# A change to a kernel

A Trainium2 kernel in raw Bass. Each change is traced through the code before it is run; then its result is given, and at the end why.

## The inputs

From the reference program:

~~~python
D_MODEL = 1024
BATCH = 1
SEQ = 512
DEPTH = 1
HG_HEADS = 4
HG_DIM = 128
HG_WIDTH = HG_HEADS * HG_DIM
HG_CHUNK = 64
AT_HEADS = 8
AT_KV_GROUPS = 2
AT_HEAD_DIM = 64
AT_WIDTH = AT_HEADS * AT_HEAD_DIM
AT_KV_WIDTH = AT_KV_GROUPS * AT_HEAD_DIM
Q_LORA = 256
IDX_HEADS = 8
IDX_DIM = 64
TOPK_MAX = 256
Q_BLOCK = 128
REL_BUCKETS = 32
REL_MAX_DIST = 128
D_FF = 4 * D_MODEL
EPS = 1e-6
IN_WIDTHS = (HG_WIDTH, HG_WIDTH, HG_WIDTH, HG_WIDTH,
             Q_LORA, AT_KV_WIDTH, AT_KV_WIDTH,
             IDX_DIM, IDX_HEADS,
             D_MODEL, D_MODEL)
IN_COLS = sum(IN_WIDTHS)
kernel_name = "hybrid_hgrn2_dsa_gated_block"
_drawn_inputs = setup_inputs
def setup_inputs(seed: int = 0) -> dict:
    key = jax.random.key(seed)
    ks = jax.random.split(key, 20)
    f32 = jnp.float32
    def w(k, shape, fan_in):
        return jax.random.normal(k, shape, f32) * (fan_in ** -0.5)
    def gain(k, shape):
        return 1.0 + 0.02 * jax.random.normal(k, shape, f32)
    return {
        "x": jax.random.normal(ks[0], (BATCH, SEQ, D_MODEL), f32),
        "attn_norm_g": gain(ks[1], (DEPTH, D_MODEL)),
        "w_in": w(ks[2], (DEPTH, D_MODEL, IN_COLS), D_MODEL),
        "hgrn_lb_logits": jax.random.normal(ks[3], (DEPTH + 1, HG_WIDTH), f32),
        "hgrn_norm_g": gain(ks[4], (DEPTH, HG_WIDTH)),
        "w_up_hgrn": w(ks[5], (DEPTH, HG_WIDTH, D_MODEL), HG_WIDTH),
        "q_norm_g": gain(ks[6], (DEPTH, Q_LORA)),
        "w_uq": w(ks[7], (DEPTH, Q_LORA, AT_WIDTH), Q_LORA),
        "w_iq": w(ks[8], (DEPTH, Q_LORA, IDX_HEADS * IDX_DIM), Q_LORA),
        "idx_k_norm_g": gain(ks[9], (DEPTH, IDX_DIM)),
        "idx_k_norm_b": 0.02 * jax.random.normal(ks[10], (DEPTH, IDX_DIM), f32),
        "rel_bias": 0.5 * jax.random.normal(ks[11], (REL_BUCKETS, AT_HEADS), f32),
        "w_up_attn": w(ks[12], (DEPTH, AT_WIDTH, D_MODEL), AT_WIDTH),
        "w_o": w(ks[13], (DEPTH, D_MODEL, D_MODEL), D_MODEL),
        "mlp_norm_g": gain(ks[14], (DEPTH, D_MODEL)),
        "w_mlp_in": w(ks[15], (DEPTH, D_MODEL, D_FF), D_MODEL),
        "w_mlp_out": w(ks[16], (DEPTH, D_FF, D_MODEL), D_FF),
        "final_norm_g": gain(ks[17], (D_MODEL,)),
    }
def setup_inputs(seed=0):
    import zlib
    import numpy as np
    out = dict(_drawn_inputs(seed))
    spreads = {}
    factors = {'hgrn_norm_g': 8.0,
     'q_norm_g': 6.429,
     'idx_k_norm_g': 6.682,
     'idx_k_norm_b': 7.197,
     'mlp_norm_g': 3.286,
     'final_norm_g': 2.863}
    for name, (base, spread) in spreads.items():
        noise = np.random.default_rng([zlib.crc32(name.encode()), seed]).standard_normal(out[name].shape)
        drawn = base * np.exp(spread * noise) if base else spread * noise
        out[name] = __import__('jax').numpy.asarray(drawn.astype(out[name].dtype))
    for name, factor in factors.items():
        out[name] = (out[name] * factor).astype(out[name].dtype)
    return out
~~~

## The kernel

This version passes the check below. Parts that the changes do not touch are left out, as marked.

~~~python
from contextlib import ExitStack
import numpy as np
import concourse.bass as bass
from concourse import mybir
F32 = mybir.dt.float32
F32R = mybir.dt.float32r
I32 = mybir.dt.int32
ALU = mybir.AluOpType
ACT = mybir.ActivationFunctionType
AX = mybir.AxisListType
P = 128
T = 512
D = 1024
NT = T // P
# ... lines 15 to 17 left out
C = P
LEVELS = 7
AH, DH = 8, 64
GR = 2
QL = 256
IH = 8
TOPK = 128
# ... lines 25 to 27 left out
NEG = -1.0e30
FILL = -3.0e38
TAKEN = -3.4e38
SLAB = 1024
# ... lines 32 to 38 stand in the diff
FB = 512
NFB = F // FB
PER_FB = 8
NSLAB = NPLAN + NFB * PER_FB
AT_SLAB = {k: n for n, k in reversed(list(enumerate(PLAN)))}
K_IDENT, K_MASK, K_RESET, K_CAUSAL = 0, P, P + LEVELS * 64, P + LEVELS * 64 + T
# ... lines 45 to 52 left out
def build(nc, x, slabs, vecs, consts, onehot, rel_bias, final_g, out):
    with ExitStack() as ctx:
        at = [0]
        base = 16512
        def place(name, off_kb, cols, dt=F32, rows=P):
            return nc.alloc_sbuf_tensor_at(name, [rows, cols], dt, offset=base + int(off_kb * 1024))
# ... lines 59 to 86 left out
        cql = place("cql", 149, 2 * T, F32R)
        kd = place("kd", 88, NT * GR * P)
        ikn = place("ikn", 92, NT * P)
# ... lines 90 to 98 stand in the diff
        hO = place("hO", 113, NT * HGW)
        oah = place("oah", 153, HG * T, F32R)
        oal = place("oal", 161, HG * T, F32R)
        bt = place("bt", 129, AH * WIN)
# ... lines 103 to 106 left out
        et = [place(f"et{i}", 177 + 2 * i, T) for i in range(2)]
# ... lines 108 to 135 left out
        nmx, esum = small[:, 104:136], small[:, 136:168]
# ... lines 137 to 140 left out
        resum = small[:, 224:226]
# ... lines 142 to 148 left out
        bank = [ctx.enter_context(nc.psum_tensor(f"bank{b}", [P, 512], F32)) for b in range(8)]
        scratch = nc.dram_tensor("bias_rows", [AH, BT_LEN], F32).ap()
# ... lines 151 to 153 left out
        full = [sem(f"full{b}") for b in range(8)]
        free = [sem(f"free{b}") for b in range(8)]
        const_in, fg_in, y_in, out_done = sem("const_in"), sem("fg_in"), sem("y_in"), sem("out_done")
        ident_in, vec_in = sem("ident_in"), sem("vec_in")
        x_in = [sem(f"x_in{t}") for t in range(NT)]
        names = ("sq_done rs_done xn_done hTh_done cqn_done kd_done stat_done mv_done ikn_done wix_done "
# ... lines 160 to 166 stand in the diff
        side = {n: [] for n in range(NPLAN)}
        uses = [0] * 8
        def take(b):
            uses[b] += 1
            return b, uses[b] - 1
        tiles = {}
        for n, (kind, j) in enumerate(PLAN):
# ... lines 174 to 180 stand in the diff
                tiles[n] = [None]
            elif kind in ("iq", "uq"):
# ... lines 183 to 192 stand in the diff
                    proj_use[b] += 1
                    r += 1
        for n in range(NPLAN):
# ... lines 196 to 202 stand in the diff
        def nextb():
            b = SIDEB[rot[0] % 4]
            rot[0] += 1
            return take(b)
        n_c0, n_c1, n_hf, n_iq, n_uq = (AT_SLAB[k, 0] for k in ("c0", "c1", "hf", "iq", "uq"))
        n_hq, n_hi, n_hg, n_ga, n_ua, n_gb, n_ub, n_wo = (
            AT_SLAB[k, 0] for k in ("hq", "hi", "hg", "ga", "ua", "gb", "ub", "wo"))
        units = [(i, h) for i in range(NT) for h in range(AH)]
        NU = len(units)
        idx_units = [(i, h) for i in (1, 2, 3) for h in range(IH)]
        rounds = TOPK // 8
        def spread(steps, first, last):
            span = last - first + 1
            for q, s in enumerate(steps):
                side[first + q * span // len(steps)].append(s)
        def file(n, *steps):
            side[n].extend(steps)
        file(n_hf + 2, ("bias_rows",))
        file(n_hq, ("log", 0), ("log", 1))
        file(n_hq + 1, ("log", 2), ("log", 3))
        file(n_hq + 2, ("diff", 0))
        file(n_hq + 3, ("diff", 1))
        n_lv = n_hq + 4
        for l in range(LEVELS):
            file(n_lv + l, ("mul", l))
            if 2 <= l + 1 < LEVELS:
                file(n_lv + l, ("diff", l + 1))
            if l:
                file(n_lv + l, ("put", l - 1))
        L_DIAG = 2
        file(n_lv + L_DIAG, ("diag",))
        file(n_lv + L_DIAG + 1, ("dput",))
        n_de = n_lv + LEVELS
# ... lines 236 to 245 stand in the diff
                file(n_ch + c, ("kT", c))
# ... lines 247 to 267 stand in the diff
        top_at, n_top = {}, 0
# ... lines 269 to 279 stand in the diff
                    for i in s[1]:
                        top_at[i, s[2]] = n_top
                        n_top += 1
        N_TOP = n_top
        mlp_bank = [(b, PRO + proj_use[b] if b < 4 else uses[b]) for b in range(8)]
        assert len({PRO + v for v in proj_use}) == 1
        MLP_K = [4, 0, 5, 6, 7, 1, 2, 3]
        MB = PRO + proj_use[0] + 1
        MB2 = [uses[4 + t] + 1 for t in range(NT)]
        by_count, seen = {}, 0
        for n, (kind, j) in enumerate(PLAN):
            if kind in ("c0", "hi", "hg", "wo") and j % 4 != 3:
# ... lines 292 to 294 left out
        def used_up(n):
            if n in by_count:
                return slab_used, by_count[n]
            b, u = c1_bank if tiles[n] == "side" else tiles[n][-1]
            return full[b], u + 1
# ... lines 300 to 365 left out
        ob3 = ob[:, :].rearrange("p (t c) -> p t c", t=NT)
# ... lines 367 to 376 left out
        def _(sp):
# ... lines 378 to 397 left out
            for n in range(SLOTS, NPLAN):
                load(n)
                if n == n_hf + 8:
                    for b, u in BK["bias_rows",]:
                        sp.wait_ge(free[b], u + 1)
                    sp.dma_start(scratch, rbias[:, :]).then_inc(S["scr_done"], 16)
            sp.wait_ge(S["mxl_done"], KD_)
# ... lines 405 to 408 left out
            sp.wait_ge(full[b], u + 1)
# ... lines 410 to 417 left out
            for q, (t, c) in enumerate(parts_out):
                sp.wait_ge(S["fin_done"], q + 1)
# ... lines 420 to 422 left out
        def _(pool):
# ... lines 424 to 428 left out
            def rsqrt_mean(dst, src, n, width):
                chain(pool.tensor_scalar(dst, src, 1.0 / width, EPS, ALU.mult, ALU.add))
                return pool.tensor_tensor(dst, dst, mhalf[:, 0:n], ALU.pow)
            chain(pool.memset(mhalf, -0.5))
            pool.memset(hA[:, :], 0.0).then_inc(S["a_zero"], 1)
            for t in range(NT):
# ... lines 435 to 446 stand in the diff
                if s[0] == "index":
                    _, u, i, h = s
                    if h == IH - 1:
                        pool.wait_ge(S["acc_done"], u + 1)
# ... lines 451 to 457 left out
                if s[0] == "attn" and s[1] < NU:
                    u = s[1]
                    i, h = units[u]
                    if u == 0:
                        b, n_ = BK["flip", AH // 2 - 1][0]
                        pool.wait_ge(free[b], n_ + 1)
                        b, n_ = BK["out", NT - 1][0]
                        pool.wait_ge(full[b], n_ + 1)
# ... lines 466 to 480 left out
            pool.wait_ge(full[b], u + 1)
# ... lines 482 to 485 left out
            pool.tensor_tensor(r2y, rsy, rsy, ALU.mult).then_inc(S["ry_done"], 1)
# ... lines 487 to 492 left out
        def _(act):
            def hi(n):
# ... lines 495 to 499 left out
            def wait_full(bu):
                act.wait_ge(full[bu[0]], bu[1] + 1)
# ... lines 502 to 512 left out
            for k in range(KD_):
                act.wait_ge(full[k], 1)
# ... lines 515 to 523 left out
            def evict(n):
# ... lines 525 to 534 left out
                if kind == "c1":
                    b, u = c1_bank
                    wait_full(c1_bank)
                    act.activation(ikT[:, :], bank[b][0:DH + IH, :], ACT.Copy).then_inc(free[b], 1)
                if kind == "hf":
                    b, u = tiles[n][0]
                    wait_full((b, u))
                    act.activation(hF[:, j * T:(j + 1) * T], bank[b][:, :], ACT.Sigmoid).then_inc(free[b], 1)
                if kind in ("iq", "uq"):
# ... lines 544 to 551 stand in the diff
                                           scale=scale).then_inc(S[signal], 1)
                if kind == "hq":
                    b, u = tiles[n][0]
                    wait_full((b, u))
                    act.activation(hQ[:, j * T:(j + 1) * T], bank[b][:, :], ACT.Copy).then_inc(free[b], 1)
                if kind == "hi" and j == 3:
                    for t, (b, u) in enumerate(tiles[n]):
                        wait_full((b, u))
                        act.activation(hV3[:, t, :], bank[b][:, :], ACT.Copy).then_inc(free[b], 1)
                if kind == "hg" and j == 3:
                    for t, (b, u) in enumerate(tiles[n]):
                        wait_full((b, u))
                        act.activation(hSG3[:, t, :], bank[b][:, :], ACT.Tanh, scale=0.5).then_inc(S["th_done"], 1)
                if kind == "ga":
                    b, u = tiles[n][0]
                    wait_full((b, u))
                    if j == 0:
                        act.wait_ge(S["acc_done"], len(idx_units))
                        act.wait_ge(S["scr_done"], 16)
# ... lines 571 to 575 left out
                if kind == "ub":
                    for q, (b, u) in enumerate(tiles[n]):
                        m = 2 * j + q
                        act.wait_ge(S["mix_done"], m + 1)
                        act.activation(mxh3[:, m, :], tha3[:, m, :], ACT.Copy).then_inc(S["mxh_done"], 1)
                    if j == 3:
                        act.dma_start(y3[:, :, :], x.rearrange("b (t p) d -> p (b t) d", p=P)).then_inc(y_in, 16)
            def do_side(s):
                k = s[0]
                if k == "ikT":
                    b, u = BK[s][0]
                    wait_full((b, u))
                    act.activation(iks[:, :], bank[b][:, 0:NT * (DH + IH)], ACT.Copy).then_inc(free[b], 1)
                if k == "cqT":
                    for q in range(2):
                        copy_out(cqh3[:, q, :], BK[s][q], "cqh_done", scale=vec[:, V_Q + q:V_Q + q + 1])
                if k == "kdT":
# ... lines 593 to 598 left out
                    act.activation(ikh[:, :], ikd[:, :], ACT.Copy).then_inc(S["ikh_done"], 1)
                if k == "index":
                    _, u, i, h = s
# ... lines 602 to 608 stand in the diff
                                   scale=DH ** -0.5).then_inc(free[b], 1)
                if k == "log":
                    j = s[1]
# ... lines 612 to 639 left out
                if k == "bt":
                    wait_full(BK["out", NT - 1][0])
                    act.wait_ge(S["scr_done"], 16)
                    src = bass.AP(tensor=scratch.tensor, offset=0, ap=[[1, P], [BT_LEN, AH], [1, WIN]])
# ... lines 644 to 655 left out
                if k == "attn":
                    u = s[1]
                    bq, btp, bv = BK[s]
                    if btp is not None:
                        v = u - 2
# ... lines 661 to 667 stand in the diff
                        i, h = units[u]
                        act.wait_ge(free[bq[0]], bq[1] + 1)
                        w = W_of(i)
                        act.activation(tt[u % 3][:, 0:w], tt[u % 3][:, 0:w], ACT.Exp, scale=-1.0,
                                       bias=nmx[:, u:u + 1], accum_out=esum[:, u:u + 1]).then_inc(S["e_done"], 1)
                if k == "obT":
                    for q in range(4):
                        copy_out(obh3[:, q, :], BK[s][q], "obh_done")
# ... lines 676 to 681 left out
            for n in range(NPLAN):
                hi(n + AHEAD)
                if n in EARLY:
                    evict(n)
                for s in side[n]:
                    do_side(s)
                if n not in EARLY:
# ... lines 689 to 705 left out
            def relu(m, it):
                act.wait_ge(full[m], in_use(m, it) + 1)
                act.activation(rt[m % 2][:, :], bank[m][:, :], ACT.Relu).then_inc(free[m], 1)
                act.wait_ge(free[m], in_use(m, it) + 1)
                act.activation(hv3[:, m, :], rt[m % 2][:, :], ACT.Square).then_inc(S["hv_done"], 1)
# ... lines 711 to 713 left out
            def block_(it):
                act.wait_ge(full[7], it + MB2[3])
# ... lines 716 to 770 left out
        def _(dve):
            def lo(n):
                s = n % SLOTS
                dve.wait_ge(hi_done, n + 1)
                dve.tensor_tensor(wlo[s][:, :], raw[s][:, :], whi[s][:, :].bitcast(F32),
                                  ALU.subtract).then_inc(lo_done, 1)
            def wait_full(bu):
                dve.wait_ge(full[bu[0]], bu[1] + 1)
            for t in range(NT):
                dve.wait_ge(S["rs_done"], t + 1)
                dve.tensor_scalar(xs3[:, t, :], xs3[:, t, :], rsx[:, t:t + 1], None,
                                  ALU.mult).then_inc(S["xn_done"], 1)
            lo(0)
            dve.wait_ge(vec_in, 16)
            dve.tensor_tensor(lbd, vec[:, V_LB0:V_LB0 + 4], vec[:, V_LB1:V_LB1 + 4],
                              ALU.subtract).then_inc(S["lbd_done"], 1)
            dve.tensor_scalar(ghg, vec[:, V_HG:V_HG + 4], 0.5, None, ALU.mult).then_inc(S["ghg_done"], 1)
            def lo_scaled(dst, bu, scale, hi_ap, hi_sem, val):
                dve.wait_ge(S[hi_sem], val)
                dve.scalar_tensor_tensor(out=dst, in0=bank[bu[0]][:, :], scalar=scale, in1=hi_ap.bitcast(F32),
                                         op0=ALU.mult, op1=ALU.subtract).then_inc(free[bu[0]], 1)
# ... lines 792 to 795 left out
            dve.tensor_scalar(oml, lb, -1.0, 1.0, ALU.mult, ALU.add).then_inc(S["lb_done"], 1)
            lo(2)
            def evict(n):
                kind, j = PLAN[n]
                if kind == "hf":
# ... lines 801 to 804 left out
                    dve.tensor_scalar(f, f, oml[:, j:j + 1], lb[:, j:j + 1], ALU.mult, ALU.add).then_inc(S["f_done"], 1)
                    dve.wait_ge(S["f_done"], j + 1)
                    dve.tensor_scalar(k, f, -1.0, 1.0, ALU.mult, ALU.add).then_inc(S["k_done"], 1)
# ... lines 808 to 817 stand in the diff
                            ins = dve.scalar_tensor_tensor(out=dst[h][rows_lo(h), :], in0=bank[b][rows_hi(h), 0:w],
                                                           scalar=scale, in1=dst[h][rows_hi(h), :].bitcast(F32),
                                                           op0=ALU.mult, op1=ALU.subtract)
                        ins.then_inc(free[b], 1)
                if kind == "hg" and j == 3:
                    for t, (b, u) in enumerate(tiles[n]):
                        dve.wait_ge(S["th_done"], t + 1)
                        dve.scalar_tensor_tensor(out=hSG3[:, t, :], in0=hSG3[:, t, :], scalar=1.0, in1=bank[b][:, :],
                                                 op0=ALU.add, op1=ALU.mult).then_inc(free[b], 1)
                if kind == "ua":
                    for q, (b, u) in enumerate(tiles[n]):
                        m = 2 * j + q
                        wait_full((b, u))
                        gb, gu = tiles[n_ga + m][0]
                        dve.wait_ge(free[gb], gu + 1)
                        dve.scalar_tensor_tensor(out=tha3[:, m, :], in0=tha3[:, m, :], scalar=1.0, in1=bank[b][:, :],
                                                 op0=ALU.add, op1=ALU.mult).then_inc(free[b], 1)
                if kind == "ub":
                    for q, (b, u) in enumerate(tiles[n]):
# ... lines 837 to 840 left out
                        dve.scalar_tensor_tensor(out=thb3[:, m, :], in0=thb3[:, m, :], scalar=1.0, in1=bank[b][:, :],
                                                 op0=ALU.add, op1=ALU.mult).then_inc(free[b], 1)
                    for q, (b, u) in enumerate(tiles[n]):
                        m = 2 * j + q
                        dve.wait_ge(free[b], u + 1)
                        dve.tensor_tensor(tha3[:, m, :], tha3[:, m, :], thb3[:, m, :], ALU.add).then_inc(S["mix_done"], 1)
                    for q in range(2):
                        m = 2 * j + q
                        dve.wait_ge(S["mxh_done"], m + 1)
                        dve.tensor_tensor(mxl3[:, m, :], tha3[:, m, :], mxh3[:, m, :].bitcast(F32),
                                          ALU.subtract).then_inc(S["mxl_done"], 1)
                if kind == "wo" and j % 4 == 3:
# ... lines 853 to 855 left out
                    for t, (b, u) in enumerate(tiles[n]):
                        wait_full((b, u))
                        yy = y3[:, t, half * 512:(half + 1) * 512]
                        dve.scalar_tensor_tensor(out=yy, in0=bank[b][:, :], scalar=0.5, in1=yy,
                                                 op0=ALU.mult, op1=ALU.add).then_inc(free[b], 1)
            def do_side(s):
                k = s[0]
                if k == "bias_rows":
# ... lines 864 to 874 stand in the diff
                                      IH ** -0.5, None, ALU.mult).then_inc(S["wix_done"], 1)
                    for t in range(NT):
                        dve.bn_stats(bst[:, 6 * t:6 * t + 6], iks3[:, t, 0:DH]).then_inc(S["stat_done"], 1)
# ... lines 878 to 881 left out
                    for t in range(NT):
                        dve.tensor_scalar(ikn4[:, t], iks3[:, t, 0:DH].unsqueeze(1).to_broadcast([P, 2, DH]),
                                          mv[:, 2 * t:2 * t + 1], rik[:, t:t + 1], ALU.subtract,
                                          ALU.mult).then_inc(S["ikn_done"], 1)
                if k == "cqT":
                    for q in range(2):
                        lo_scaled(cql3[:, q, :], BK[s][q], vec[:, V_Q + q:V_Q + q + 1], cqh3[:, q, :], "cqh_done", q + 1)
                if k == "kdT":
                    for g in range(GR):
                        b, u = BK[s][g]
                        dve.wait_ge(S["kdh_done"], g + 1)
                        dve.tensor_tensor(kdl3[:, g, :], bank[b][:, :], kdh3[:, g, :].bitcast(F32),
                                          ALU.subtract).then_inc(free[b], 1)
                    b, u = BK[s][2]
# ... lines 896 to 901 stand in the diff
                    dve.wait_ge(free[b], n_ + 1)
                    w = wix[:, i * IH + h:i * IH + h + 1]
                    r_ = rel[u % 2][:, 0:W_of(i)]
                    if h == 0:
                        dve.tensor_scalar(sc_of(i), r_, w, None, ALU.mult).then_inc(S["acc_done"], 1)
                    else:
                        dve.wait_ge(S["acc_done"], u)
                        dve.scalar_tensor_tensor(out=sc_of(i), in0=r_, scalar=w, in1=sc_of(i), op0=ALU.mult,
                                                 op1=ALU.add).then_inc(S["acc_done"], 1)
                if k == "top":
                    _, tiles_, r_ = s
                    for i in tiles_:
                        if r_ == 0:
                            dve.wait_ge(S["causal_done"], i)
                        else:
                            dve.wait_ge(S["rep_done"], top_at[i, r_ - 1] + 1)
                        dve.max(mx8[:, 8 * (i - 1):8 * i], sc_of(i)).then_inc(S["max_done"], 1)
                    for i in tiles_:
                        dve.wait_ge(S["max_done"], top_at[i, r_] + 1)
                        dve.match_replace(sc_of(i), mx8[:, 8 * (i - 1):8 * i], sc_of(i), TAKEN).then_inc(S["rep_done"], 1)
                if k == "mask":
# ... lines 923 to 925 left out
                    else:
                        dve.wait_ge(S["rep_done"], top_at[i, rounds - 1] + 1)
                        dve.tensor_scalar(sc_of(i), sc_of(i), (FILL + TAKEN) / 2, NEG, ALU.is_gt,
                                          ALU.mult).then_inc(S["am_done"], 1)
                if k == "log":
# ... lines 931 to 934 left out
                    dve.tensor_tensor_scan(f, reset, f, 0.0, ALU.mult, ALU.add).then_inc(S["scan_done"], 1)
                if k == "diff":
                    l = s[1]
                    B, H = 2 << l, 1 << l
# ... lines 939 to 944 left out
                    dve.tensor_tensor(xx[:, :, H:B], f[:, :, H:B], mid, ALU.subtract).then_inc(S["diff_done"], 1)
                    dve.tensor_tensor(xx[:, :, 0:H], mid, f[:, :, 0:H], ALU.subtract).then_inc(S["diff_done"], 1)
                if k == "mul":
                    l = s[1]
                    B, H = 2 << l, 1 << l
# ... lines 950 to 959 left out
                if k == "put":
                    l = s[1]
                    B, H = 2 << l, 1 << l
                    if l == 0:
                        dve.wait_ge(S["a_zero"], 1)
                    mask = cst[:, K_MASK + 64 * l:K_MASK + 64 * l + 64].rearrange("p (n h) -> p n h", h=H)
                    mask = mask.unsqueeze(1).to_broadcast([P, 8, C // B, H]).bitcast(I32)
# ... lines 967 to 975 left out
                if k == "dput":
                    mask = ident.unsqueeze(1).to_broadcast([P, 4, C]).bitcast(I32)
# ... lines 978 to 983 left out
                if k == "decay_k":
                    wait_full(BK["mul", LEVELS - 2][1])
                    dve.tensor_tensor(hX[1][:, :].rearrange("p (u t) -> p u t", t=C),
                                      hf_u[:, :, C - 1:C].to_broadcast([P, 16, C]), hf_u[:, :, :],
                                      ALU.subtract).then_inc(S["d1_done"], 1)
                if k == "use_k":
# ... lines 990 to 992 left out
                    dve.tensor_tensor(hK[:, :], hK[:, :], hX[1][:, :], ALU.mult).then_inc(S["kk_done"], 1)
                if k == "use_q":
                    dve.wait_ge(S["d0_done"], 1)
                    dve.tensor_tensor(hQ[:, :], hQ[:, :], hX[0][:, :], ALU.mult).then_inc(S["qd_done"], 1)
                if k == "state":
# ... lines 998 to 1000 left out
                    for h in range(HG):
# ... lines 1002 to 1005 left out
                        else:
                            b, u = BK["out", c][0]
                            dve.wait_ge(full[b], u + 1)
# ... lines 1009 to 1012 left out
                if k == "on":
                    c = s[1]
                    dve.wait_ge(S["ro_done"], c + 1)
                    b, u = tiles[n_hg + 3][c]
                    dve.wait_ge(free[b], u + 1)
                    for h in range(HG):
                        o = hO3[:, c, h * P:(h + 1) * P]
                        dve.scalar_tensor_tensor(out=o, in0=o, scalar=rso[:, 4 * c + h:4 * c + h + 1],
                                                 in1=hSG3[:, c, h * P:(h + 1) * P], op0=ALU.mult,
                                                 op1=ALU.mult).then_inc(S["on_done"], 1)
# ... lines 1023 to 1025 left out
                if k == "attn":
                    u = s[1]
                    bq, btp, bv = BK[s]
                    if u < NU:
                        i, h = units[u]
                        w = W_of(i)
                        wait_full(bq)
                        dve.wait_ge(S["bm_done"], u + 1)
                        if u >= 3:
# ... lines 1035 to 1051 stand in the diff
                        dve.wait_ge(S["obh_done"], q + 1)
                        dve.tensor_tensor(obl3[:, q, :], bank[b][:, :], obh3[:, q, :].bitcast(F32),
                                          ALU.subtract).then_inc(free[b], 1)
            for n in range(NPLAN):
                first = [s for s in side[n] if s[0] in ("mul", "put")]
# ... lines 1057 to 1059 left out
                if n in EARLY:
                    evict(n)
                for s in side[n]:
                    if s not in first:
                        do_side(s)
                if n not in EARLY:
                    evict(n)
            for q, k in enumerate(MLP_K):
                lo_scaled(hTl3[:, k, :], mlp_bank[k], vec[:, V_MLP + k:V_MLP + k + 1], hTh3[:, k, :], "hTh_done",
                          KD_ + q + 1)
            def final(t):
                dve.wait_ge(S["rf_done"], t + 1)
                for c in OUT_PARTS[t]:
                    dve.scalar_tensor_tensor(out=ys3[:, t, c], in0=y3[:, t, c], scalar=rsf[:, t:t + 1], in1=fg[:, c],
                                             op0=ALU.mult, op1=ALU.mult).then_inc(S["fin_done"], 1)
            def lo_op(q, src, it):
                s = (NPLAN + q) % SLOTS
                dve.wait_ge(hi_done, it * WPB + (NPLAN + q + 1))
                dve.tensor_tensor(wlo[s][:, :], src[:, :], whi[s][:, :].bitcast(F32), ALU.subtract).then_inc(lo_done, 1)
# ... lines 1079 to 1082 left out
            def w_sum(out_, a_, b_, after, it):
                if after:
                    dve.wait_ge(S["wt_done"], it * 4 + after)
                dve.tensor_tensor(out_[:, :], a_[:, :], b_[:, :], ALU.subtract).then_inc(S["wt_done"], 1)
            def arrived(k, it):
                dve.wait_ge(br_in[k], it * 16 + 16)
            def s_sum(out_, a_, b_, op, it, hv_count=0, after=0):
                if hv_count:
                    dve.wait_ge(S["hv_done"], it * 4 + hv_count)
# ... lines 1092 to 1094 left out
            def a_lo(k, it):
                dve.wait_ge(S["ah_done"], it * 7 + (k + 1))
                dve.tensor_tensor(two(al[k]), a_src[k], two(ah[k]).bitcast(F32), ALU.subtract).then_inc(S["al_done"], 1)
# ... lines 1098 to 1206 left out
        def _(pe):
            def wait_free(bu):
                if bu[1]:
                    pe.wait_ge(free[bu[0]], bu[1])
# ... lines 1211 to 1284 left out
            def do_side(s):
# ... lines 1286 to 1309 left out
                if k == "index":
                    _, u, i, h = s
                    b, n_ = BK[s][0]
                    if u == 0:
# ... lines 1314 to 1316 left out
                        pe.wait_ge(S["ikl_done"], 1)
# ... lines 1318 to 1320 left out
                    pe.matmul(bank[b][:, 0:W_of(i)], q_, ikl[:, 0:W_of(i)], start=False, stop=True).then_inc(full[b], 1)
                if k == "mul":
                    l = s[1]
                    B, H = 2 << l, 1 << l
                    pe.wait_ge(S["xm_done"], 2 * (l + 1))
                    xu = hX[l % 2][:, :].rearrange("p (u t) -> p u t", t=C)
                    for q, bu in enumerate(BK[s]):
# ... lines 1328 to 1333 left out
                        ins.then_inc(full[bu[0]], 1)
                if k == "diag":
                    for q, bu in enumerate(BK[s]):
# ... lines 1337 to 1341 left out
                        ins.then_inc(full[bu[0]], 1)
                if k == "kT":
                    c = s[1]
                    if c == 0:
                        pe.wait_ge(S["kk_done"], 1)
                    transposes(BK[s][0], [hk_u[:, h * NT + c, :] for h in range(HG)])
                if k == "state":
                    c = s[1]
                    bs = BK[s][0]
# ... lines 1351 to 1357 stand in the diff
                        ins = pe.matmul(bank[bs[0]][:, h * P:(h + 1) * P], hKT[:, h * P:(h + 1) * P],
                                        hV3[:, c, h * P:(h + 1) * P], start=True, stop=True)
                    ins.then_inc(full[bs[0]], 1)
                if k == "out":
# ... lines 1362 to 1377 left out
                    ins.then_inc(full[bo[0]], 1)
# ... lines 1379 to 1382 left out
                if k == "flip":
# ... lines 1384 to 1387 left out
                    pe.matmul(bank[b][:, :], flip, bt[:, 512 * h:512 * h + 512], start=True, stop=True).then_inc(full[b], 1)
                if k == "attn":
                    u = s[1]
                    bq, btp, bv = BK[s]
                    if u < NU:
                        i, h = units[u]
                        if u == 0:
                            for q in range(4):
                                b_, u_ = tiles[n_uq][q]
                                pe.wait_ge(free[b_], u_ + 1)
                            for q in range(GR):
                                b_, u_ = BK["kdT",][q]
# ... lines 1400 to 1403 left out
                        pe.matmul(bank[bq[0]][:, 0:w], q_, kdl3[:, h // 4, 0:w], start=False,
                                  stop=True).then_inc(full[bq[0]], 1)
                    if btp is not None:
                        v = u - 2
                        i, h = units[v]
                        pe.wait_ge(S["e_done"], v + 1)
                        transposes(btp, [tt[v % 3][:, q * P:(q + 1) * P] for q in range(i + 1)])
                    if bv is not None:
                        v = u - 3
# ... lines 1413 to 1425 stand in the diff
                        transposes(BK[s][q], [ob3[:, t, q * P:(q + 1) * P] for t in range(NT)])
            for n in range(NPLAN):
                mms(n)
                for s in side[n]:
# ... lines 1430 to 1432 left out
            for t in range(NT):
                b, u = tiles[n_wo + 7][t]
                pe.wait_ge(free[b], u + 1)
                for k in MLP_K[0:5]:
                    ins = pe.transpose(bank[k][:, t * P:(t + 1) * P], y3[:, t, k * P:(k + 1) * P], ident)
                    if t == NT - 1:
                        ins.then_inc(full[k], 1)
            for k in MLP_K[5:8]:
                transposes(mlp_bank[k], [y3[:, t, k * P:(k + 1) * P] for t in range(NT)])
            def hidden(m, it):
# ... lines 1443 to 1451 left out
                ins.then_inc(full[m], 1)
            def block_(it, begin=False, end=False):
                for m in range(4):
                    hidden(m, it)
                for p in range(len(PRODUCTS)):
# ... lines 1457 to 1461 left out
                    for q in range(2):
# ... lines 1463 to 1471 left out
                        ins.then_inc(full[b], 1)
# ... lines 1473 to 1517 left out
def kernel(x, attn_norm_g, w_in, hgrn_lb_logits, hgrn_norm_g, w_up_hgrn, q_norm_g, w_uq, w_iq, idx_k_norm_g,
# ... lines 1519 to 1531 left out
    uq, iq = np.asarray(w_uq)[0], np.asarray(w_iq)[0]
# ... lines 1533 to 1536 left out
    for kind, j in PLAN:
        if kind in by_token:
            parts.append(wi[2 * P * j:2 * P * (j + 1), by_token[kind]:by_token[kind] + 512])
        elif kind in by_feature:
# ... lines 1541 to 1543 left out
        elif kind in ("iq", "uq"):
            parts.append(iq if kind == "iq" else uq)
        elif kind in ("ua", "ub"):
# ... lines 1547 to 1568 left out
~~~

## The check

Each version is built for the chip and then run in the instruction-level simulator with its race detector on. The run must end, and the outputs must be finite and agree with the reference within bounds. A version can fail by a data race, a semaphore race, a deadlock, NaN or inf, wrong values, a read of memory that it has not written, or a refusal by the build. The simulator fills memory that was never written with NaN and refuses most reads of bytes that still belong to an earlier tile.

## Change 1, to the kernel above

~~~diff
--- before.py
+++ after.py
@@ -32,7 +32,7 @@
 SLOTS = 4
 AHEAD = 3
 PLAN = ([("hf", j) for j in range(4)] + [("hq", j) for j in range(4)] + [("c0", j) for j in range(4)]
-        + [("c1", 0)] + [("hi", j) for j in range(4)] + [("iq", 0)]
+        + [("c1", 0)] + [("hi", 0), ("hi", 1), ("iq", 0), ("hi", 2), ("hi", 3)]
         + [("hg", j) for j in range(4)] + [("uq", 0)] + [("ga", j) for j in range(8)] + [("ua", j) for j in range(4)]
         + [("gb", j) for j in range(8)] + [("ub", j) for j in range(4)] + [("wo", j) for j in range(8)])
 NPLAN = len(PLAN)
@@ -90,9 +90,9 @@
         iqs = place("iqs", 181, IH * TI, F32R)
         ikl = place("ikl", 193, T, F32R)
         ikT = place("ikT", 191, T, rows=DH + IH)
-        rel = [place(f"rel{i}", 161 + 2 * i, T) for i in range(2)]
-        ikd = place("ikd", 165, T)
-        ikh = place("ikh", 167, T, F32R)
+        rel = [place("rel0", 195, T), place("rel1", 92, T)]
+        ikd = place("ikd", 197.5, T)
+        ikh = place("ikh", 94, T, F32R)
         rbias = place("rbias", 195, BT_LEN, rows=AH)
         oneh = place("oneh", 197.5, BT_LEN, rows=BUCKETS)
         rb = place("rb", 200, AH, rows=BUCKETS)
@@ -160,7 +160,7 @@
                  "cqh_done acc_done causal_done max_done rep_done am_done lbd_done lbs_done lb_done ghg_done "
                  "f_done k_done ln_done scan_done th_done diff_done ex_done xm_done a_zero d0_done d1_done "
                  "e1_done qd_done kk_done ro_done on_done oah_done scr_done bt_in bm_done e_done "
-                 "rsum_done obh_done mix_done mxh_done mxl_done hv_done hh_done hl_done fin_done rq_done "
+                 "rsum_done pv_done ob_done obh_done mix_done mxh_done mxl_done hv_done hh_done hl_done fin_done rq_done "
                  "rik_done ry_done rf_done pool_step acc_zero wt_done s_done ah_done al_done ymix_done mix_step iqh_done aqh_done kdh_done ikh_done ikl_done")
         S = {n: sem(n) for n in names.split()}
         SQ_X, SQ_CQ, SQ_HG, SQ_Y, SQ_F = 0, NT, 2 * NT, 2 * NT + 4 * HG, 3 * NT + 4 * HG
@@ -174,7 +174,7 @@
             if kind in ("c0", "hi", "hg") and j == 0 or kind == "wo" and j % 4 == 0:
                 tiles[n] = [None] * NT
             elif kind in ("c0", "hi", "hg", "wo"):
-                tiles[n] = n - 1 if isinstance(tiles[n - 1], list) else tiles[n - 1]
+                tiles[n] = AT_SLAB[kind, j - j % 4]
             elif kind == "c1":
                 tiles[n] = "side"
             elif kind in ("hf", "hq", "ga", "gb"):
@@ -183,10 +183,11 @@
                 tiles[n] = [None] * 4
             else:
                 tiles[n] = [None] * 2
+        n_iq = AT_SLAB["iq", 0]
         r = 0
         proj_use = [0] * 4
         for n in range(NPLAN):
-            if isinstance(tiles[n], list):
+            if isinstance(tiles[n], list) and n != n_iq:
                 for q in range(len(tiles[n])):
                     b = r % 4
                     tiles[n][q] = (b, proj_use[b])
@@ -196,7 +197,7 @@
             if isinstance(tiles[n], int):
                 tiles[n] = tiles[tiles[n]]
         PRO = 1
-        tiles = {n: v if v == "side" else [(b, u + PRO) for b, u in v] for n, v in tiles.items()}
+        tiles = {n: v if v == "side" or n == n_iq else [(b, u + PRO) for b, u in v] for n, v in tiles.items()}
         uses[4:8] = [PRO] * 4
         SIDEB = [4, 5, 6, 7]
         rot = [0]
@@ -236,10 +237,10 @@
         file(n_de - 1, ("decay_k",))
         file(n_de, ("put", LEVELS - 1), ("use_k",), ("decay_q",))
         file(n_de + 1, ("use_q",))
-        file(n_hi, ("ikT",))
-        file(n_hi + 1, ("prep",))
-        file(n_hi + 2, ("cqT",))
-        file(n_hi + 3, ("kdT",))
+        file(n_c1, ("prep_q",))
+        side[n_hi][:0] = [("ikT",), ("cqT",)]
+        file(n_hi + 1, ("prep_k",))
+        side[n_iq][:0] = [("kdT",)]
         n_ch = n_hi + 4
         for c in range(NT):
             if c < NT - 1:
@@ -247,21 +248,20 @@
             if c < NT - 1:
                 file(n_ch + c + 1, ("state", c))
             file(n_ch + c + 1, ("out", c))
-        spread([("index", u, i, h) for u, (i, h) in enumerate(idx_units)], n_hg, n_uq)
+        spread([("index", u, i, h) for u, (i, h) in enumerate(idx_units)], n_iq + 2, n_hg + 3)
         file(max(n_hg + 3, n_ch + NT), ("bt", ))
         file(n_ga, *[("on", c) for c in range(NT)])
         spread([("flip", h) for h in range(AH // 2)], n_ga + 2, n_ga + 4)
         file(n_ga + 4, ("oaT",))
         spread([("attn", u) for u in range(NU + 3)], n_ga + 5, n_gb + 5)
-        spread([("top", (1,), r_) for r_ in range(rounds)], n_hg + 2, n_ga + 1)
-        spread([("top", (2,), r_) for r_ in range(rounds)], n_ga, n_ga + 6)
-        file(n_ga, ("mask", 0))
-        file(n_ga + 2, ("mask", 1))
-        file(n_ga + 7, ("mask", 2))
-        spread([("top", (3,), r_) for r_ in range(rounds)], n_ga + 5, n_gb - 1)
-        file(n_gb, ("mask", 3))
+        spread([("top", (1,), r_) for r_ in range(rounds)], n_hg + 1, n_uq)
+        spread([("top", (2,), r_) for r_ in range(rounds)], n_hg + 3, n_ga + 3)
+        file(n_ga, ("mask", 0), ("mask", 1))
+        file(n_ga + 4, ("mask", 2))
+        spread([("top", (3,), r_) for r_ in range(rounds)], n_ga + 2, n_ga + 8)
+        file(n_ga + 9, ("mask", 3))
         file(n_gb + 6, ("obT",))
-        EARLY = (n_hi + 3, n_iq, n_uq, n_hg + 3)
+        EARLY = (AT_SLAB["hi", 3], n_iq, n_uq, n_hg + 3)
         need = {"bias_rows": 1, "ikT": 1, "cqT": 2, "kdT": 3, "index": 1, "mul": 2, "diag": 4, "kT": 1, "out": 1, "state": 1,
                 "oaT": 4, "flip": 1, "obT": 4}
         BK = {}
@@ -269,11 +269,15 @@
         for n in range(NPLAN):
             if n == n_c1:
                 c1_bank = nextb()
+            if n == n_iq:
+                tiles[n] = [nextb() for _ in range(4)]
             for s in side[n]:
                 if s[0] == "attn":
                     u = s[1]
+                    if u == 3:
+                        pv_bank = take(7)
                     BK[s] = (take(4 + u % 2) if u < NU else None, take(6) if 2 <= u <= NU + 1 else None,
-                             take(7) if u >= 3 else None)
+                             pv_bank if u >= 3 else None)
                 elif s[0] in need:
                     BK[s] = [nextb() for _ in range(need[s[0]])]
                 elif s[0] == "top":
@@ -435,12 +439,13 @@
                 pool.wait_ge(S["sq_done"], SQ_X + t + 1)
                 rsqrt_mean(rsx[:, t:t + 1], ssx[:, t:t + 1], 1, D).then_inc(S["rs_done"], 1)
             def do_side(s):
-                if s[0] == "prep":
+                if s[0] == "prep_q":
                     pool.wait_ge(S["sq_done"], SQ_CQ + NT)
                     rsqrt_mean(rsq, ssq, NT, QL).then_inc(S["rq_done"], 1)
                     for g in range(GR):
                         src = c03[:, :, QL + DH * g:QL + DH * g + DH].unsqueeze(2).to_broadcast([P, NT, 2, DH])
                         pool.tensor_copy(kd5[:, :, g], src).then_inc(S["kd_done"], 1)
+                if s[0] == "prep_k":
                     pool.wait_ge(S["mv_done"], NT)
                     mv3 = mv.rearrange("p (t c) -> p t c", c=2)
                     rsqrt_mean(rik, mv3[:, :, 1], NT, 1).then_inc(S["rik_done"], 1)
@@ -544,8 +549,10 @@
                     dst, w, scale, signal = ((iqs_h, TI, 1.0, "iqh_done") if kind == "iq" else
                                              (aqs_h, T, DH ** -0.5, "aqh_done"))
                     if kind == "uq":
-                        wait_full(BK["out", NT - 1][0])
+                        act.wait_ge(S["acc_done"], len(idx_units))
                     for q, (b, u) in enumerate(tiles[n]):
+                        if kind == "uq" and q == 2:
+                            wait_full(BK["out", NT - 1][0])
                         wait_full((b, u))
                         for h in (2 * q, 2 * q + 1):
                             act.activation(dst[h][rows_hi(h), :], bank[b][rows_hi(h), 0:w], ACT.Copy,
@@ -602,7 +609,7 @@
                     b, n_ = BK[s][0]
                     wait_full((b, n_))
                     if u == 0:
-                        act.wait_ge(S["kk_done"], 1)
+                        act.wait_ge(S["scr_done"], 16)
                     if u >= 2:
                         act.wait_ge(S["acc_done"], u - 1)
                     act.activation(rel[u % 2][:, 0:W_of(i)], bank[b][:, 0:W_of(i)], ACT.Relu,
@@ -661,7 +668,7 @@
                         i, h = units[v]
                         wait_full(btp)
                         if v >= 2:
-                            wait_full(BK["attn", v + 1][2])
+                            act.wait_ge(S["pv_done"], v - 1)
                         act.activation(et[v % 2][:, 0:W_of(i)], bank[6][:, 0:W_of(i)],
                                        ACT.Copy).then_inc(free[6], 1)
                     if u < NU:
@@ -808,10 +815,6 @@
                 if kind in ("iq", "uq"):
                     dst, w, scale, hi_sem = ((iqs_h, TI, 1.0, "iqh_done") if kind == "iq" else
                                              (aqs_h, T, DH ** -0.5, "aqh_done"))
-                    if kind == "iq":
-                        dve.wait_ge(S["ikh_done"], 1)
-                        dve.tensor_tensor(ikl[:, :], ikd[:, :], ikh[:, :].bitcast(F32),
-                                          ALU.subtract).then_inc(S["ikl_done"], 1)
                     for q, (b, u) in enumerate(tiles[n]):
                         dve.wait_ge(S[hi_sem], 2 * q + 2)
                         for h in (2 * q, 2 * q + 1):
@@ -864,11 +867,12 @@
                     b, u = BK[s][0]
                     wait_full((b, u))
                     dve.tensor_copy(rbias[:, :], bank[b][0:AH, 0:BT_LEN]).then_inc(free[b], 1)
-                if k == "prep":
+                if k == "prep_q":
                     dve.wait_ge(S["rq_done"], 1)
                     for t in range(NT):
                         q = c03[:, t, 0:QL]
                         dve.tensor_scalar(q, q, rsq[:, t:t + 1], None, ALU.mult).then_inc(S["cqn_done"], 1)
+                if k == "prep_k":
                     b, u = BK["ikT",][0]
                     dve.wait_ge(free[b], u + 1)
                     dve.tensor_scalar(wix.rearrange("p (t h) -> p t h", t=NT), iks3[:, :, DH:DH + IH],
@@ -896,6 +900,8 @@
                     wait_full((b, u))
                     dve.tensor_scalar(ikd[:, :], bank[b][:, :], vec[:, V_IKG:V_IKG + 1], vec[:, V_IKB:V_IKB + 1],
                                       ALU.mult, ALU.add).then_inc(free[b], 1)
+                    dve.wait_ge(S["ikh_done"], 1)
+                    dve.tensor_tensor(ikl[:, :], ikd[:, :], ikh[:, :].bitcast(F32), ALU.subtract).then_inc(S["ikl_done"], 1)
                 if k == "index":
                     _, u, i, h = s
                     b, n_ = BK[s][0]
@@ -1035,17 +1041,20 @@
                             wait_full(BK["attn", u - 1][1])
                         dve.tensor_tensor_reduce(tt[u % 3][:, 0:w], bank[bq[0]][:, 0:w], bm[u % 2][:, 0:w], -1.0,
                                                  3.4e38, ALU.add, ALU.min, nmx[:, u:u + 1]).then_inc(free[bq[0]], 1)
-                    if bv is not None:
-                        v = u - 3
-                        i, h = units[v]
-                        dve.wait_ge(S["e_done"], v + 1)
-                        if v >= 2:
-                            dve.wait_ge(free[7], BK["attn", v + 1][2][1] + 1)
-                        dve.reciprocal(resum[:, v % 2:v % 2 + 1], esum[:, v:v + 1]).then_inc(S["rsum_done"], 1)
-                        wait_full(bv)
-                        dve.wait_ge(S["rsum_done"], v + 1)
-                        dve.tensor_scalar(ob3[:, i, h * DH:(h + 1) * DH], bank[7][:, 0:DH], resum[:, v % 2:v % 2 + 1],
-                                          None, ALU.mult).then_inc(free[7], 1)
+                    if bv is not None and units[u - 3][1] == AH - 1:
+                        i = units[u - 3][0]
+                        e_ = esum[:, AH * i:AH * i + AH]
+                        dve.wait_ge(S["e_done"], AH * (i + 1))
+                        dve.reciprocal(e_, e_).then_inc(S["rsum_done"], 1)
+                        if i < NT - 1:
+                            dve.wait_ge(S["pv_done"], AH * (i + 1))
+                        else:
+                            wait_full(bv)
+                        dve.wait_ge(S["rsum_done"], i + 1)
+                        dve.tensor_tensor(ob3[:, i, :].rearrange("p (h d) -> p h d", h=AH),
+                                          bank[7][:, :].rearrange("p (h d) -> p h d", h=AH),
+                                          e_.unsqueeze(2).to_broadcast([P, AH, DH]),
+                                          ALU.mult).then_inc(S["ob_done"] if i < NT - 1 else free[7], 1)
                 if k == "obT":
                     for q in range(4):
                         b, u = BK[s][q]
@@ -1351,7 +1360,7 @@
                     b, u = BK["kT", c][0]
                     pe.wait_ge(free[b], u + 1)
                     if c == 0:
-                        for b, u in tiles[n_hi + 3]:
+                        for b, u in tiles[AT_SLAB["hi", 3]]:
                             pe.wait_ge(free[b], u + 1)
                     wait_free(bs)
                     for h in range(HG):
@@ -1413,13 +1422,16 @@
                         i, h = units[v]
                         b6 = BK["attn", v + 2][1]
                         pe.wait_ge(free[6], b6[1] + 1)
-                        wait_free(bv)
+                        if v == 0:
+                            wait_free(bv)
+                        elif h == 0:
+                            pe.wait_ge(S["ob_done"], i)
                         g = h // 4
                         for q in range(i + 1):
-                            ins = pe.matmul(bank[7][:, 0:DH], et[v % 2][:, q * P:(q + 1) * P],
+                            ins = pe.matmul(bank[7][:, h * DH:(h + 1) * DH], et[v % 2][:, q * P:(q + 1) * P],
                                             c03[:, q, QL + GR * DH + g * DH:QL + GR * DH + (g + 1) * DH],
                                             start=q == 0, stop=q == i)
-                        ins.then_inc(full[7], 1)
+                        ins.then_inc(S["pv_done"] if v < NU - 1 else full[7], 1)
                 if k == "obT":
                     pe.wait_ge(free[7], BK["attn", NU + 2][2][1] + 1)
                     for q in range(4):
~~~

### Trace

1. Hunks in order.
- PLAN: `("iq", 0)` moves between hi1 and hi2.
- Placement: rel0 to 195, rel1 to 92, ikd to 197.5, ikh to 94.
- Names: new `pv_done`, `ob_done`.
- Tiles: continuation slabs found by `AT_SLAB`; iq leaves banks 0–3, no PRO offset, takes four side banks.
- Sides: prep split into prep_q and prep_k; cqT, kdT, index, top, mask moved; EARLY index.
- Bank 7: one `pv_bank` for all PV units.
- Pool/DVE prep split; ACT uq waits; index u==0 waits `scr_done`; et waits `pv_done`; ikl moves into kdT; DVE normalises eight heads at once; PE PV columns and waits.

2. Tiles. The hi group is one list at hi0; hi1, hi2, hi3 get `AT_SLAB["hi", 0]`. For wo4..7, `j - j % 4` = 4, which holds its own list. Ints resolve through `tiles[tiles[n]]`. Does dropping iq unbalance `assert len({PRO + v ...}) == 1`? It removes four consecutive uses, one per bank; the equality holds. The open hi accumulation in banks 0–3 is untouched by iq in banks 4–7, so no start flag clears its written bits. `tiles[n_iq]` is filled in the BK loop before `used_up` reads `tiles[n][-1]`.

3. Side rotation by hand, n_lv = n_c0, so c1 = n_lv+4, hi0 = n_lv+5, iq = n_lv+7 = n_de. bias_rows 4; mul0 5,6; mul1 7,4; mul2 5,6; diag 7,4,5,6; mul3 7,4; c1 5; mul4 6,7; ikT 4; cqT 5,6; mul5 7,4; mul6 5,6; iq 7,4,5,6; kdT 7,4,5; kT0 6.
Does PE block at cqT on bank 6? That bank is freed by put 4, in DVE's `first` list at hi0, which needs mul4's full from the previous slab. It closes.
Does iq block on banks 5,6? They belong to mul6, freed by put 6, filed at n_de = n_iq. EARLY evict(n_iq) on DVE waits for ACT's iq copies, which need PE, which needs put 6. So `first` must run before evict. The list excluded by `if s not in first` is consumed in the left-out lines 1057–1059, printed ahead of `if n in EARLY`. That placement breaks the cycle; the lines themselves are not visible.

4. kdT after iq: PE waits for iq's frees, given by the early DVE evict. The added `dve.wait_ge(S["ikh_done"], 1)` follows the DVE instruction that writes ikd and increments free; ACT's ikh copy follows that free. No circular wait. PE's index u==0 waits `ikl_done`, which kdT now produces.

5. New addresses. Is ikd over oneh safe? oneh is read by the bias_rows matmul; DVE waited for that bank's full before copying rbias, and ikd comes later on DVE. rel0 covers 195–197, over rbias, whose last reader is the scratch DMA; `act.wait_ge(S["scr_done"], 16)` stands before the first write, and 16 is the full DMA count that the Trainium skill (DMA: Bandwidth & Descriptors) requires. That DMA's own wait is on bias_rows being freed, and it stands behind the loads up to slab 8, all of them ahead of the index steps, so no cycle.
rel1 covers 92–94, over ikn. ikn's reader is the kdT transpose; rel1 is first written at u=1 after a later matmul's full. The skill's TensorE page has MATMULs complete in program order, so the read is over. ikh at 94–96 starts where ikn ends (512 fp32 = 2 KiB). Other tenants of 94–96 are in left-out lines.

6. rel rotation: u=2 waits acc_done 1, u=23 waits 22; rel[u%2] was last read by unit u-2. Closed by `act.wait_ge(S["acc_done"], u - 1)`.
The uq eviction now waits for acc_done 24 before any aqs write, and for out3 before q==2. Index spreads over slabs hi3, hg0..hg3: units 0–4, 5–9, 10–14, 15–19, 20–23. All precede uq on every queue, so neither wait can hang. With 24 accumulates done, every index matmul has also finished with ikh, ikl and iqs. What the first half of aqs covers is not printed.

7. prep_q at c1: Pool waits sq_done to SQ_CQ+NT from c0; DVE scales the cq columns, Pool copies disjoint k columns. cqT at hi0 follows. prep_k at hi1 reads iks after the ikT free, and Pool's rik waits mv_done. Both halves keep their waits. kd, cql and iqs are written earlier than before; the other placements that may lie on their bytes are partly left out.

8. Top and mask. Tile 1's last unit, 7, is at hg0; top 1 starts at hg1. Unit 15 is at hg2; top 2 starts at hg3. Unit 23 is at hg3; top 3 starts n_ga+2. `top_at` counts in the same slab order DVE runs. Interleaved tiles use separate mx8 columns. Masks at n_ga, n_ga, n_ga+4, n_ga+9 follow their last rounds at n_uq, n_ga+3, n_ga+8, and keep order 0..3. Attention spans 13 slabs: u=8 is at n_ga+7, u=16 at n_ga+10, u=24 at n_ga+13, each after its mask.

9. Bank 7. Each head's `start=q == 0` clears written bits over the whole bank × quadrants, the skill's PSUM page says, but not data. Heads finish one after another, so no partial sum is open when the bits clear; head 0's columns keep finished data. DVE reads 512 columns after pv_done 8, 16, 24, or full[7] for the last tile: all written.
Can PE overwrite while DVE reads? v=8 waits ob_done 1, v=16 waits 2, v=24 waits 3; DVE increments after each read. v=0 uses `wait_free(bv)`. Last unit v=31 increments full[7] only, so pv_done ends at 31.
et: v=2 waits pv_done 1, v=31 waits 30; both reachable, and each means unit v-2 is read.

10. Hang check there: at step 10 DVE needs pv_done 8, from PE's step 10 with v=7 and h=7, no ob wait. PE's ob wait is at step 11. Exp for unit 7 is at step 7. No cycle.

11. In-place reciprocal on esum[8i..8i+7] waits e_done 8(i+1); ACT's later accumulators hit other columns. The multiply waits rsum_done i+1, which the skill's VectorE page requires since DRAIN is no fence. Operands: one PSUM input, one SBUF broadcast, shapes [P,8,64] all round; legal. obT waits free[7], last of DVE's ob writes. `BK["attn", NU + 2][2]` is still pv_bank. Bank 7 later counts follow `uses[7]`, so MLP counts shift with it.

12. No printed line shows a fault. The riskiest new access is rel1 at 92 beside the earlier aqs write, closed by `act.wait_ge(S["acc_done"], len(idx_units))`. What remains is unseen tenants of 88–96 and of the buffers written earlier (kd, cql, iqs), and the place of `first` on DVE; a failure would most likely be a race there. The forecast is a pass.

Verdict before the run: it passes the check (chance of passing: 75 in 100).

### Result

The version passed the check. It also gave the right result on a Trainium2 chip.

## Why change 1 passed

A near version deadlocked:

~~~text
DeadlockException: Deadlock detected!
simulate(): machine quiescent with 48 timeline(s) still parked — deadlock:
  core 0 I-1661: parked on SemWait { wait: SyncWait { sync_type: semaphore, id: 147, ant_name: Some("cqh_done"), wait_mode: sem_ge_imm, wait_value: Some(2), wait_reg: None }, receive_overhead_ns: 7 }
  core 0 I-207: parked on SemWait { wait: SyncWait { sync_type: semaphore, id: 109, ant_name: Some("lo_done"), wait_mode: sem_ge_imm, wait_value: Some(18), wait_reg: None }, receive_overhead_ns: 0 }
[cut]
~~~

From that version to this one:

~~~diff
--- before.py
+++ after.py
@@ -239,7 +239,7 @@
         file(n_de + 1, ("use_q",))
         file(n_c1, ("prep_q",))
-        file(n_hi, ("ikT",), ("cqT",))
+        side[n_hi][:0] = [("ikT",), ("cqT",)]
         file(n_hi + 1, ("prep_k",))
-        file(n_iq, ("kdT",))
+        side[n_iq][:0] = [("kdT",)]
         n_ch = n_hi + 4
         for c in range(NT):
~~~

The easiest place to break was PE's cqT transpose in the side-bank rotation, kept right by `side[n_hi][:0] = [("ikT",), ("cqT",)]`. `n_hi` equals `n_lv + 5`, so that slab also holds mul 5, and put 4 in DVE's `first`. With the prefix, the order after mul 4 (banks 6, 7) is ikT 4, cqT 5, 6, mul 5 on 7, 4. Bank 6 is then freed by put 4, in the same slab, whose operands mul 4 filled a slab earlier.

The near version appended the two, giving mul 5 banks 4, 5, ikT 6 and cqT 7, 4. Bank 4 is freed only by put 5, filed at `n_lv + 6`, the next slab on DVE. DVE stops earlier, in cqT's `lo_scaled(..., "cqh_done", q + 1)` with q = 1, because ACT's second copy waits for PE and PE waits for put 5. The message's park on `cqh_done` for 2 is that wait. The `lo_done` park at 18 is likely a follower held up by the stopped DVE.

The rule comes from the code: banks rotate in the list order of the side steps, and ACT runs the steps in that order, while DVE takes a slab's mul and put steps out into `first`. The lines that run `first` are left out.

The trace in hindsight. Step 3 decided it: it recounted the rotation, put cqT on banks 5 and 6, and closed bank 6 with put 4. The near run fails at the same cqT, in the same slab, because its bank waits on put 5, which DVE reaches one slab later. Step 3's place for `first` rests on left-out lines, as it says. Steps 5, 6, 7 and 12 leave unseen tenants of 88 to 96, and the buffers written earlier, open; the simulator pass and the correct chip run show no failure there, without proving an order. Step 12 guesses that a failure would be a race, and names rel1 beside the aqs write without its printed address; the observed near failure is a deadlock in the bank order.

To carry over. When steps share a rotating set of PSUM banks, recount the rotation after any reordering, and check that each bank's previous holder is freed by an instruction earlier on its queue than anything that waits on the new holder.
